# A change to a kernel

A Trainium2 kernel in Tile for eight cores. Each change is traced through the code before it is run; then its result is given, and at the end why.

## The inputs

From the reference program:

~~~python
D_MODEL = 1024
BATCH = 1
SEQ = 256
DEPTH = 1
D_MIX = D_MODEL
D_CONV = D_MIX // 2
D_ATTN = D_MIX - D_CONV
CONV_WIDTH = 3
ATTN_HEADS = 8
HEAD_DIM = D_ATTN // ATTN_HEADS
MOBA_BLOCK = 256
MOBA_TOPK = 3
Q_CHUNK = 128
D_PROJ = 3 * D_CONV + 3 * D_ATTN
PEER_HEADS = 8
PEER_NKEYS = 128
PEER_N = PEER_NKEYS * PEER_NKEYS
PEER_DKEY = 256
PEER_TOPK = 16
PEER_CHUNK = 128
EPS = 1e-6
NEG = -1e30
kernel_name = "hymba_conv_moba_peer_block"
_drawn_inputs = setup_float32
def setup_float32(seed: int = 0) -> dict:
    key = jax.random.key(0)
    ks = jax.random.split(key, 16)
    f32 = jnp.float32
    nrm = lambda k, shape, sc: jax.random.normal(k, shape, f32) * sc
    gain = lambda k, n: 1.0 + 0.02 * jax.random.normal(k, (DEPTH, n), f32)
    return {
        "x": jax.random.normal(ks[0], (BATCH, SEQ, D_MODEL), f32),
        "norm_mix_g": gain(ks[1], D_MODEL),
        "w_in": nrm(ks[2], (DEPTH, D_MODEL, D_PROJ), D_MODEL ** -0.5),
        "conv_w": nrm(ks[3], (DEPTH, CONV_WIDTH, D_CONV), CONV_WIDTH ** -0.5),
        "norm_conv_out_g": gain(ks[4], D_CONV),
        "norm_attn_out_g": gain(ks[5], D_ATTN),
        "w_out": nrm(ks[6], (DEPTH, D_MIX, D_MODEL), D_MIX ** -0.5),
        "norm_ffn_g": gain(ks[7], D_MODEL),
        "peer_w_query": nrm(ks[8], (DEPTH, D_MODEL, PEER_HEADS * PEER_DKEY), D_MODEL ** -0.5),
        "peer_sub_keys1": nrm(ks[9], (DEPTH, PEER_HEADS, PEER_NKEYS, PEER_DKEY // 2), (PEER_DKEY // 2) ** -0.5),
        "peer_sub_keys2": nrm(ks[10], (DEPTH, PEER_HEADS, PEER_NKEYS, PEER_DKEY // 2), (PEER_DKEY // 2) ** -0.5),
        "peer_down": nrm(ks[11], (DEPTH, PEER_N, D_MODEL), D_MODEL ** -0.5),
        "peer_up": nrm(ks[12], (DEPTH, PEER_N, D_MODEL), 0.5),
        "final_norm_g": 1.0 + 0.02 * jax.random.normal(ks[13], (D_MODEL,), f32),
    }
def setup_float32(seed=0):
    import zlib
    import numpy as np
    out = dict(_drawn_inputs(seed))
    spreads = {}
    factors = {}
    for name, (base, spread) in spreads.items():
        noise = np.random.default_rng([zlib.crc32(name.encode()), seed]).standard_normal(out[name].shape)
        drawn = base * np.exp(spread * noise) if base else spread * noise
        out[name] = __import__('jax').numpy.asarray(drawn.astype(out[name].dtype))
    for name, factor in factors.items():
        out[name] = (out[name] * factor).astype(out[name].dtype)
    return out
def setup_inputs():
    return {k: jnp.asarray(v).astype(jnp.bfloat16) for k, v in setup_float32(0).items()}
~~~

## The kernel

This version passes the check below. Lines that stand in the diff are not repeated here, as marked.

~~~python
import numpy as np
from concourse import mybir, bass
G8 = [list(range(8))]
A = mybir.AluOpType
AF = mybir.ActivationFunctionType
BF = mybir.dt.bfloat16
F32 = mybir.dt.float32
U32 = mybir.dt.uint32
I32 = mybir.dt.int32
X = mybir.AxisListType.X
EPS = 1e-6
NEG = -1e30
def input_shard_spec():
# ... lines 14 to 19 stand in the diff
        "peer_sub_keys2": (None, c, None, None),
        "peer_down": (None, c, None),
        "peer_up": (None, c, None),
    }
def kernel(tc, ins, outs):
    nc = tc.nc
    V, S, P, T = nc.vector, nc.scalar, nc.gpsimd, nc.tensor
    out = outs[0]
    with tc.sbuf_pool(name="sb", bufs=1) as pool, tc.psum_pool(name="ps", bufs=2) as pp:
        def sb(name, shape, dt=BF, tag=None):
            return pool.tile(list(shape), dt, name=name, tag=tag or name)
        def psD(name="psd", dt=F32, n=512):
            return pp.tile([128, n], dt, name=name, tag="D")
        def psS(name="pss", dt=F32, n=512):
            return pp.tile([128, n], dt, name=name, tag="S")
        def psG(name="psg", dt=F32, n=512):
# ... lines 36 to 50 stand in the diff
        for s, base in enumerate([1536, 2048, 2560, 512, 1024, 0]):
            nc.sync.dma_start(
                out=w[:, :, s, :],
                in_=wi[:, bass.ds(pid * 64 + base, 64)].rearrange("(a p) f -> p a f", p=128),
# ... lines 55 to 85 stand in the diff
        V.tensor_scalar(identf[:], dmat[:], 128.0, None, A.is_equal)
        ident = sb("ident", [128, 128])
        V.tensor_copy(ident[:], identf[:])
        d16 = sb("d16", [128, 128], I32)
        V.tensor_scalar(d16[:], dmat[:], 15, None, A.bitwise_and)
        m16 = sb("m16", [128, 128], F32)
        V.tensor_scalar(m16[:], d16[:], 0.0, None, A.is_equal)
        cmask = sb("cmask", [128, 128])
        V.tensor_scalar(cmask[:], dmat[:], 128.0, NEG, A.is_gt, A.mult)
        onesf = sb("onesf", [128, 128], F32)
# ... lines 96 to 113 stand in the diff
        P.iota(iorep[:], pattern=[[1, 128], [0, 16]], base=0, channel_multiplier=0, allow_small_or_imprecise_dtypes=True)
# ... lines 115 to 163 stand in the diff
            S.activation(rstd[:], lnx[:], AF.Exp, scale=-0.5)
            diag = sb("diag", [128, 2, 128], F32)
            rps = psS("rps")
            for tt in range(2):
                V.tensor_scalar(diag[:, tt, :], identf[:], rstd[:, tt : tt + 1], None, A.mult)
# ... lines 169 to 217 stand in the diff
            for k in range(8):
                T.matmul(bps[0:64, 0:256], w[:, k, 5, :], xT[:, k, :], start=(k == 0), stop=(k == 7))
            hS = sb("hS", [64, 256], F32)
            u = sb("u", [64, 258], F32)
            V.memset(u[:, 0:2], 0.0)
            cS = sb("cS", [64, 256], F32)
            bS = sb("bS", [64, 256], F32)
# ... lines 225 to 290 stand in the diff
            ktp = psS("ktp", BF, 1024)
            kyT = sb("kyT", [128, 2, 128])
# ... lines 293 to 304 stand in the diff
            vt = sb("vt", [128, 2, 2, 16], F32)
# ... lines 306 to 312 stand in the diff
                A.bitwise_and, A.bitwise_or,
            )
            for tt in range(2):
                for hf in range(2):
                    i = tt * 2 + hf
                    V.max(vt[:, tt, hf, 0:8], sE[:, i, :])
            for tt in range(2):
                for hf in range(2):
                    i = tt * 2 + hf
                    V.match_replace(tmp[:, i, :], vt[:, tt, hf, 0:8], sE[:, i, :], -3.0e38)
            for tt in range(2):
# ... lines 324 to 333 stand in the diff
            NC = 76
            cand = sb("cand", [128, 2, NC], F32)
            code = sb("code", [128, 2, NC], U32)
            vd4 = vd[:].rearrange("p (a b) k -> p a b k", a=2)
            off = 0
            for k0, k1, n2 in ((0, 1, 16), (1, 4, 8), (4, 16, 3)):
                n1 = k1 - k0
                sh = [128, 2, n1, n2]
                for dst, src, op in ((cand, vd4, A.add), (code, cd[:], A.bitwise_or)):
                    V.tensor_tensor(
                        dst[:, :, off : off + n1 * n2].rearrange("p a (b c) -> p a b c", b=n1),
                        src[:, :, 0, k0:k1].unsqueeze(3).broadcast_to(sh),
                        src[:, :, 1, 0:n2].unsqueeze(2).broadcast_to(sh),
                        op,
                    )
                off += n1 * n2
            cm = sb("cm", [128, 2, NC], F32)
            V.scalar_tensor_tensor(cm[:].bitcast(U32), cand[:].bitcast(U32), 0xFFFFC000, code[:], A.bitwise_and, A.bitwise_or)
            cm2 = sb("cm2", [128, 2, NC], F32)
            tv = sb("tv", [128, 2, 16], F32)
            for tt in range(2):
                V.max(tv[:, tt, 0:8], cm[:, tt, :])
            for tt in range(2):
                V.match_replace(cm2[:, tt, :], tv[:, tt, 0:8], cm[:, tt, :], -3.0e38)
            for tt in range(2):
                V.max(tv[:, tt, 8:16], cm2[:, tt, :])
            pk = sb("pk", [128, 16, 2, 3])
            tb = sb("tb", [128, 2, 16], F32)
            V.tensor_scalar(tb[:].bitcast(U32), tv[:].bitcast(U32), 0xFFFFC000, 0x2000, A.bitwise_and, A.bitwise_or)
            dd = sb("dd", [128, 2, 16], F32)
            V.tensor_tensor(dd[:], tb[:], tb[:, :, 0:1].broadcast_to([128, 2, 16]), A.subtract)
            th = sb("th", [128, 2, 16], F32)
            S.activation(th[:], dd[:], AF.Tanh, scale=0.5)
            ci = sb("ci", [128, 2, 2, 16], U32)
            V.tensor_scalar(ci[:, :, 0, :], tv[:].bitcast(U32), 7, 0x7F, A.logical_shift_right, A.bitwise_and)
            V.tensor_scalar(ci[:, :, 1, :], tv[:].bitcast(U32), 0x7F, None, A.bitwise_and)
            V.tensor_copy(pk[:, :, :, 0:2].rearrange("p k a q -> p a q k"), ci[:])
            den = sb("den", [128, 2, 16], F32)
            V.tensor_scalar(den[:], th[:], -1.0, 1.0, A.mult, A.add)
            rden = sb("rden", [128, 2, 16], F32)
            V.reciprocal(rden[:], den[:])
            ee = sb("ee", [128, 2, 16], F32)
            V.scalar_tensor_tensor(ee[:], th[:], 1.0, rden[:], A.add, A.mult)
            zz = sb("zz", [128, 2], F32)
# ... lines 378 to 401 stand in the diff
                for q in range(3):
                    lhs = ev3[:].rearrange("p r (k z) -> p (r k) z", z=6)[:, :, tt * 3 + q]
                    T.matmul(slp[:, q * 16 : q * 16 + 16], lhs, selc[:], start=True, stop=True)
                hk = sb(f"hk{tt}", [128, 3, 16])
                V.tensor_copy(hk[:].rearrange("p a b -> p (a b)"), slp[:, 0:48])
                eq1 = sb(f"eq1{tt}", [128, 128, 16], tag="eq1")
                av = sb(f"av{tt}", [128, 128, 16], tag=("t1", "av1")[tt])
                bv = sb(f"bv{tt}", [128, 128, 16], tag=("t0", "t2")[tt])
                bc = lambda q: hk[:, q, :].unsqueeze(1).broadcast_to([128, 128, 16])
                V.tensor_tensor(bv[:], iorep[:], bc(1), A.is_equal)
                V.tensor_tensor(eq1[:], iorep[:], bc(0), A.is_equal)
                V.tensor_tensor(av[:], eq1[:], bc(2), A.mult)
                gs = sb(f"gs{tt}", [128, 128, 16], tag=("t3", "gs1")[tt])
                for j4 in range(4):
                    gp = psG("gp")
                    for j in range(4):
                        jj = 4 * j4 + j
                        T.matmul(gp[:, j * 128 : j * 128 + 128], bv[:, :, jj], av[:, :, jj], start=True, stop=True)
                    dst = gs[:, :, 4 * j4 : 4 * j4 + 4].rearrange("p i j -> p j i")
                    src = gp[:].rearrange("p (j i) -> p j i", j=4)
                    if j4 % 2:
                        V.tensor_copy(dst, src)
# ... lines 424 to 454 stand in the diff
                fr = psS("fr")
                T.matmul(fr[:, 0:1], m16[:], fsq[:], start=True, stop=True)
                fl = sb(f"fl{tt}", [128, 1], F32)
                frs = sb(f"frs{tt}", [128, 1], F32)
                S.activation(fl[:], fr[:, 0:1], AF.Ln, bias=eps[:], scale=1.0 / 1024)
                S.activation(frs[:], fl[:], AF.Exp, scale=-0.5)
                fo.append(sb(f"fo{tt}", [128, 128]))
                V.scalar_tensor_tensor(fo[tt][:], fp[:, 0:128], frs[:, 0:1], gfin[:], A.mult, A.mult)
                send(evf[tt][:], fo[tt][:], repeat="R (b p) f -> S (R p) (b f)", sizes={"p": 16, "b": 8})
                nc.sync.dma_start(out=out[0, tt * 128 : tt * 128 + 128, :], in_=evf[tt][:])
~~~

## The check

Each version is built for the chip and then run in the instruction-level simulator with its race detector on. The run must end, and the outputs must be finite and agree with the reference within bounds. A version can fail by a data race, a semaphore race, a deadlock, NaN or inf, wrong values, a read of memory that it has not written, or a refusal by the build. The simulator fills memory that was never written with NaN and refuses most reads of bytes that still belong to an earlier tile. Tile gives a tile its slot at its first write; tiles of one tag take their slots in the order in which the code first writes them, while other ready work may be reordered; a deadlock over slots is found when the kernel is built.

## Change 1, to the kernel above

~~~diff
--- before.py
+++ after.py
@@ -14,6 +14,9 @@
     c = ("core_a", "core_b", "hbm")
     return {
         "conv_w": (None, None, c),
+        "norm_ffn_g": (None, c),
+        "norm_attn_out_g": (None, c),
+        "norm_conv_out_g": (None, c),
         "w_out": (None, None, c),
         "peer_w_query": (None, None, c),
         "peer_sub_keys1": (None, c, None, None),
@@ -36,15 +39,19 @@
             return pp.tile([128, n], dt, name=name, tag="G")
         def psO(name="pso", dt=F32, n=512):
             return pp.tile([128, n], dt, name=name, tag="O")
+        SY, DA = mybir.DependencyClass.Sync, mybir.DependencyReason.DATA
+        def gate(later, first):
+            tc.add_manual_dep(later.ins, first.ins.name, mybir.DependencyInfo(SY, DA), reason="pace the weight loads")
         xs = sb("xs", [128, 2, 1024], tag="t0")
         x = ins["x"][0]
-        nc.sync.dma_start(out=xs[:, 0, :], in_=x[0:128, :])
-        nc.scalar.dma_start(out=xs[:, 1, :], in_=x[128:256, :])
-        grow = sb("grow", [24, 128])
-        nc.scalar.dma_start(out=grow[0:8, :], in_=ins["norm_mix_g"][0].rearrange("(a b) -> a b", a=8))
-        nc.scalar.dma_start(out=grow[8:16, :], in_=ins["norm_ffn_g"][0].rearrange("(a b) -> a b", a=8))
-        nc.scalar.dma_start(out=grow[16:24, 0:64], in_=ins["norm_attn_out_g"][0].rearrange("(a b) -> a b", a=8))
-        nc.scalar.dma_start(out=grow[16:24, 64:128], in_=ins["norm_conv_out_g"][0].rearrange("(a b) -> a b", a=8))
+        for h in range(2):
+            for tt in range(2):
+                (nc.sync, nc.scalar)[tt].dma_start(
+                    out=xs[:, tt, h * 512 : h * 512 + 512], in_=x[tt * 128 : tt * 128 + 128, h * 512 : h * 512 + 512]
+                )
+        grow = sb("grow", [8, 128])
+        nc.scalar.dma_start(out=grow[:], in_=ins["norm_mix_g"][0].rearrange("(a b) -> a b", a=8))
+        S.preload_act_table_set("natural_log_exp_and_others")
         pid = nc.sync.partition_id()
         wi = ins["w_in"][0]
         w = sb("w", [128, 8, 6, 64], tag="t3")
@@ -55,31 +62,42 @@
             )
         cw = sb("cw", [64, 3])
         nc.sync.dma_start(out=cw[:], in_=ins["conv_w"][0].rearrange("k c -> c k"))
-        wo = sb("wo", [128, 8, 128])
-        wod = ins["w_out"][0]
-        nc.sync.dma_start(out=wo[0:64], in_=wod[512:1024, :].rearrange("(a p) f -> p a f", p=64))
-        nc.sync.dma_start(out=wo[64:128], in_=wod[0:512, :].rearrange("(a p) f -> p a f", p=64))
+        gsm = sb("gsm", [128, 3])
+        nc.sync.dma_start(out=gsm[:, 0:1], in_=ins["norm_ffn_g"][0].unsqueeze(1))
+        nc.sync.dma_start(out=gsm[0:64, 1:2], in_=ins["norm_attn_out_g"][0].unsqueeze(1))
+        nc.sync.dma_start(out=gsm[0:64, 2:3], in_=ins["norm_conv_out_g"][0].unsqueeze(1))
         xsl = sb("xsl", [128, 2, 128])
         nc.sync.dma_start(out=xsl[:], in_=x[:, bass.ds(pid * 128, 128)].rearrange("(a p) f -> p a f", p=128))
+        wo = sb("wo", [64, 2, 8, 128], tag="gs1")
+        wod = ins["w_out"][0]
+        nc.sync.dma_start(out=wo[:, 1], in_=wod[0:512, :].rearrange("(a p) f -> p a f", p=64))
+        nc.sync.dma_start(out=wo[:, 0], in_=wod[512:1024, :].rearrange("(a p) f -> p a f", p=64))
         keys = sb("keys", [128, 2, 128])
         nc.sync.dma_start(out=keys[:, 0, :], in_=ins["peer_sub_keys1"][0, 0])
         nc.sync.dma_start(out=keys[:, 1, :], in_=ins["peer_sub_keys2"][0, 0])
         dn = [sb(f"dn{i}", [128, 2, 1024]) for i in range(8)]
         dnd = ins["peer_down"][0].rearrange("(a p) f -> p a f", p=128)
-        for i in range(8):
-            nc.sync.dma_start(out=dn[i][:], in_=dnd[:, 2 * i : 2 * i + 2, :])
-        wq = sb("wq", [128, 8, 256])
-        nc.sync.dma_start(out=wq[:], in_=ins["peer_w_query"][0].rearrange("(a p) f -> p a f", p=128))
+        wq = sb("wq", [128, 8, 256], tag="t2")
         up = sb("up", [128, 16, 1024])
         upd = ins["peer_up"][0].rearrange("(a p) f -> p a f", p=128)
-        for i in range(8):
-            nc.sync.dma_start(out=up[:, 2 * i : 2 * i + 2, :], in_=upd[:, 2 * i : 2 * i + 2, :])
+        def load_dn(i):
+            return nc.sync.dma_start(out=dn[i][:], in_=dnd[:, 2 * i : 2 * i + 2, :])
+        def load_up(i):
+            return nc.sync.dma_start(out=up[:, 2 * i : 2 * i + 2, :], in_=upd[:, 2 * i : 2 * i + 2, :])
+        load_dn(0)
+        nc.sync.dma_start(out=wq[:], in_=ins["peer_w_query"][0].rearrange("(a p) f -> p a f", p=128))
+        g1 = [load_dn(1), load_dn(2)]
+        g2 = [load_dn(i) for i in (3, 4, 5, 6, 7)] + [load_up(i) for i in (0, 1, 2)]
         gfin = sb("gfin", [128, 128])
+        gfd = ins["final_norm_g"].rearrange("(b f) -> b f", b=8)
         for b in range(8):
-            nc.sync.dma_start(
-                out=gfin[16 * b : 16 * b + 16, :],
-                in_=ins["final_norm_g"][128 * b : 128 * b + 128].unsqueeze(0).broadcast_to([16, 128]),
-            )
+            g2.append(nc.sync.dma_start(out=gfin[16 * b : 16 * b + 16], in_=gfd[b : b + 1].broadcast_to([16, 128])))
+        g3 = [load_up(i) for i in (3, 4, 5, 6, 7)]
+        wz = sb("wz", [128, 256])
+        V.memset(wz[:], 0.0)
+        for i in range(14):
+            wps = psO("wps")
+            T.matmul(wps[:, 0:256], wz[:, 0:128], wz[:], start=True, stop=True)
         dmat = sb("dmat", [128, 128], I32)
         P.iota(dmat[:], pattern=[[1, 128]], base=128, channel_multiplier=-1)
         identf = sb("identf", [128, 128], F32)
@@ -96,18 +114,8 @@
         V.memset(onesf[:], 1.0)
         eps = sb("eps", [128, 1], F32)
         V.memset(eps[:], EPS)
-        blk = sb("blk", [128, 2])
-        V.memset(blk[:], 0.0)
-        V.memset(blk[0:64, 0:1], 1.0)
-        V.memset(blk[64:128, 1:2], 1.0)
         onec = sb("onec", [128, 1])
         V.memset(onec[:], 1.0)
-        blki = sb("blki", [16, 128], I32)
-        P.iota(blki[:], pattern=[[1, 2], [0, 64]], base=0, channel_multiplier=1)
-        blkj = sb("blkj", [16, 128], I32)
-        V.tensor_scalar(blkj[:], blki[:], 1, None, A.bitwise_and)
-        blk16 = sb("blk16", [16, 128], F32)
-        V.tensor_scalar(blk16[:], blkj[:], 0.0, None, A.is_equal)
         iow = sb("iow", [128, 4, 128], I32)
         P.iota(iow[:], pattern=[[0, 4], [1, 128]], base=0, channel_multiplier=0)
         iorep = sb("iorep", [128, 128, 16])
@@ -115,49 +123,55 @@
         voff = sb("voff", [128, 2, 2], F32)
         V.memset(voff[:], 0.0)
         V.memset(voff[:, :, 0:1], 0.25)
-        xpad = [sb(f"xpad{i}", [128, 1152]) for i in range(2)]
-        for i in range(2):
-            P.memset(xpad[i][:], 0.0)
+        idpad = sb("idpad", [128, 1024])
+        P.memset(idpad[:], 0.0)
         pidv = nc.vector.partition_id()
         selc = sb("selc", [128, 16])
         V.tensor_copy(selc[:], ident[:, bass.ds(pidv * 16, 16)])
-        every1 = sb("every1", [128, 8, 256])
-        rows1 = sb("rows1", [16, 256], F32)
+        V.tensor_copy(idpad[:, bass.ds(pidv * 128, 128)], ident[:])
+        evC = sb("evC", [64, 8, 256])
+        evA = sb("evA", [64, 8, 256])
+        rowsC = sb("rowsC", [8, 256], F32)
+        rowsA = sb("rowsA", [8, 256], F32)
         xg = sb("xg", [128, 8, 256])
         rows2 = sb("rows2", [8, 256], F32)
-        xown = sb("xown", [128, 8, 2, 16])
         ev3 = sb("ev3", [128, 8, 96])
         ge = [sb(f"ge{i}", [128, 8, 256]) for i in range(2)]
-        red = [sb(f"red{i}", [128, 8, 128]) for i in range(2)]
+        red = [[sb(f"red{i}{n}", [128, 8, 64]) for n in range(2)] for i in range(2)]
         evf = [sb(f"evf{i}", [128, 1024]) for i in range(2)]
-        bufs = [every1, rows1, xg, rows2, xown, ev3, *ge, *red, *evf]
-        with tc.collective(replica_groups=G8, shared_outs=[b[:] for b in bufs], sems=12) as cc:
+        bufs = [evC, evA, rowsC, rowsA, xg, rows2, ev3, *ge, *red[0], *red[1], *evf]
+        with tc.collective(replica_groups=G8, shared_outs=[b[:] for b in bufs], sems=len(bufs)) as cc:
             sems = list(cc.sems)
             def send(dst, src, **kw):
                 s = sems.pop(0)
                 inc = cc.remote_dma_broadcast_einops(dst, src, remote_sem=s, **kw)
                 cc.wait_inc(s, inc, acquire=[dst])
             gps = psS("gps", BF, 1024)
-            T.transpose(gps[:, 0:24], grow[:], ident[0:24, 0:24])
-            gT = sb("gT", [128, 24], F32)
-            V.tensor_copy(gT[:], gps[:, 0:24])
+            T.transpose(gps[:, 0:8], grow[:], ident[0:8, 0:8])
+            gT = sb("gT", [128, 8], F32)
+            V.tensor_copy(gT[:], gps[:, 0:8])
+            gf = sb("gf", [128, 3], F32)
+            V.tensor_copy(gf[:, 0:1], gsm[:, 0:1])
+            V.tensor_copy(gf[0:64, 1:3], gsm[0:64, 1:3])
             xT = sb("xT", [128, 8, 256], tag="t1")
             for h in range(2):
-                pt = psD("xtp", BF, 1024)
-                pv = pt[:].rearrange("p (k t) -> p k t", k=4)
-                for tt in range(2):
-                    for k in range(4):
-                        kk = 4 * h + k
-                        T.transpose(pv[:, k, tt * 128 : tt * 128 + 128], xs[:, tt, kk * 128 : kk * 128 + 128], ident[:])
-                if h == 0:
-                    V.tensor_tensor(xT[:, 0:4, :], pv, gT[:, 0:4].unsqueeze(2).broadcast_to([128, 4, 256]), A.mult)
-                else:
-                    for k in range(4):
-                        S.activation(xT[:, 4 + k, :], pv[:, k, :], AF.Copy, scale=gT[:, 4 + k : 5 + k])
+                for c in range(2):
+                    pt = (psD if c == 0 else psG)("xtp", BF, 1024)
+                    pv = pt[:, 0:512].rearrange("p (k t) -> p k t", k=2)
+                    kk = 4 * h + 2 * c
+                    for tt in range(2):
+                        for k in range(2):
+                            T.transpose(pv[:, k, tt * 128 : tt * 128 + 128], xs[:, tt, (kk + k) * 128 : (kk + k) * 128 + 128], ident[:])
+                    if c == 0:
+                        V.tensor_tensor(xT[:, kk : kk + 2, :], pv, gT[:, kk : kk + 2].unsqueeze(2).broadcast_to([128, 2, 256]), A.mult)
+                    else:
+                        for k in range(2):
+                            S.activation(xT[:, kk + k, :], pv[:, k, :], AF.Copy, scale=gT[:, kk + k : kk + k + 1])
             ssq = sb("ssq", [128, 2], F32)
-            junk = sb("junk", [128, 1024])
-            for tt in range(2):
-                S.activation(junk[:], xs[:, tt, :], AF.Square, accum_out=ssq[:, tt : tt + 1])
+            junk = sb("junk", [128, 1024], tag="ob1")
+            junk2 = sb("junk2", [128, 1024], tag="ob0")
+            S.activation(junk[:], xs[:, 0, :], AF.Square, accum_out=ssq[:, 0:1])
+            V.tensor_tensor_reduce(junk2[:], xs[:, 1, :], xs[:, 1, :], 1.0, 0.0, A.mult, A.add, ssq[:, 1:2])
             lnx = sb("lnx", [128, 2], F32)
             rstd = sb("rstd", [128, 2], F32)
             S.activation(lnx[:], ssq[:], AF.Ln, bias=eps[:], scale=1.0 / 1024)
@@ -169,49 +183,55 @@
                 T.matmul(rps[:, tt * 128 : tt * 128 + 128], onesf[:], diag[:, tt, :], start=True, stop=True)
             rx = sb("rx", [128, 256], F32)
             V.tensor_copy(rx[:], rps[:, 0:256])
+            rs8 = sb("rs8", [128, 2], F32)
+            V.tensor_scalar(rs8[:], rstd[:], 0.125, None, A.mult)
             qk = psG("qk")
             for k in range(8):
                 T.matmul(qk[:, 0:256], w[:, k, 0:2, :], xT[:, k, :], start=(k == 0), stop=(k == 7))
             qT = sb("qT", [64, 256])
             kT = sb("kT", [64, 256])
-            V.tensor_tensor(qT[:], qk[0:64, 0:256], rx[0:64, :], A.mult)
+            S.activation(qT[:], qk[0:64, 0:256], AF.Copy)
             V.tensor_tensor(kT[:], qk[64:128, 0:256], rx[64:128, :], A.mult)
-            vps = psO("vps")
-            for tt in range(2):
-                for k in range(8):
-                    T.matmul(vps[:, tt * 64 : tt * 64 + 64], xT[:, k, tt * 128 : tt * 128 + 128], w[:, k, 2, :], start=(k == 0), stop=(k == 7))
-            vv = sb("vv", [128, 2, 64])
-            for tt in range(2):
-                S.activation(vv[:, tt, :], vps[:, tt * 64 : tt * 64 + 64], AF.Copy, scale=rstd[:, tt : tt + 1])
-            mT = sb("mT", [128, 256])
+            mA = sb("mA", [64, 256])
             rmax = sb("rmax", [128, 2], F32)
             nb = sb("nb", [128, 2], F32)
             rsum = sb("rsum", [128, 2], F32)
             rinv = sb("rinv", [128, 2], F32)
             pr = sb("pr", [128, 2, 256])
             pn = sb("pn", [128, 2, 256])
-            sps = psG("sps")
-            for qt in range(2):
+            spt = [psG("sps0"), psO("sps1")]
+            for qt in (1, 0):
                 n = 128 * (qt + 1)
-                sv = sps[:, qt * 256 : qt * 256 + n]
+                sv = spt[qt][:, 0:n]
                 T.matmul(sv, qT[:, qt * 128 : qt * 128 + 128], kT[:, 0:n], start=True, stop=False)
-                T.matmul(sps[:, qt * 256 + n - 128 : qt * 256 + n], ident[:], cmask[:], start=False, stop=True)
+                T.matmul(spt[qt][:, n - 128 : n], ident[:], cmask[:], start=False, stop=True)
                 V.reduce_max(rmax[:, qt : qt + 1], sv, axis=X)
-                V.tensor_scalar(nb[:, qt : qt + 1], rmax[:, qt : qt + 1], -0.125, None, A.mult)
-                S.activation(pr[:, qt, 0:n], sv, AF.Exp, bias=nb[:, qt : qt + 1], scale=0.125, accum_out=rsum[:, qt : qt + 1])
+                V.scalar_tensor_tensor(nb[:, qt : qt + 1], rmax[:, qt : qt + 1], -1.0, rs8[:, qt : qt + 1], A.mult, A.mult)
+                S.activation(pr[:, qt, 0:n], sv, AF.Exp, bias=nb[:, qt : qt + 1], scale=rs8[:, qt : qt + 1], accum_out=rsum[:, qt : qt + 1])
                 V.reciprocal(rinv[:, qt : qt + 1], rsum[:, qt : qt + 1])
                 V.tensor_scalar(pn[:, qt, 0:n], pr[:, qt, 0:n], rinv[:, qt : qt + 1], None, A.mult)
+            vps = psS("vps")
+            for tt in range(2):
+                for k in range(8):
+                    T.matmul(vps[:, tt * 64 : tt * 64 + 64], xT[:, k, tt * 128 : tt * 128 + 128], w[:, k, 2, :], start=(k == 0), stop=(k == 7))
+            vv = sb("vv", [128, 2, 64])
+            for tt in range(2):
+                S.activation(vv[:, tt, :], vps[:, tt * 64 : tt * 64 + 64], AF.Copy, scale=rstd[:, tt : tt + 1])
             ptp = psO("ptp", BF, 1024)
-            T.transpose(ptp[:, 0:128], pn[:, 0, 0:128], ident[:])
+            pT = sb("pT", [128, 384])
             T.transpose(ptp[:, 128:256], pn[:, 1, 0:128], ident[:])
             T.transpose(ptp[:, 256:384], pn[:, 1, 128:256], ident[:])
-            pT = sb("pT", [128, 384])
+            T.transpose(ptp[:, 0:128], pn[:, 0, 0:128], ident[:])
             V.tensor_copy(pT[:], ptp[:, 0:384])
             ops = psG("ops")
             T.matmul(ops[0:64, 0:256], vv[:, 0, :], pT[:, 0:256], start=True, stop=False)
             T.matmul(ops[0:64, 128:256], vv[:, 1, :], pT[:, 256:384], start=False, stop=True)
-            S.activation(mT[0:64, :], ops[0:64, 0:256], AF.Copy)
-            chp = psO("chp")
+            mAi = V.tensor_scalar(mA[:], ops[0:64, 0:256], gf[0:64, 1:2], None, A.mult)
+            sqA = sb("sqA", [64, 256])
+            S.activation(sqA[:], ops[0:64, 0:256], AF.Square)
+            for d in g1:
+                gate(d, mAi)
+            chp = psD("chp")
             for k in range(8):
                 T.matmul(chp[:, 0:256], w[:, k, 3:5, :], xT[:, k, :], start=(k == 0), stop=(k == 7))
             bps = psS("bps")
@@ -225,66 +245,77 @@
             V.tensor_tensor(hS[:], chp[64:128, 0:256], rx[64:128, :], A.mult)
             V.tensor_tensor(cS[:], chp[0:64, 0:256], rx[0:64, :], A.mult)
             V.tensor_tensor(bS[:], bps[0:64, 0:256], rx[0:64, :], A.mult)
-            P.tensor_tensor(u[:, 2:258], cS[:], hS[:], A.mult)
+            V.tensor_tensor(u[:, 2:258], cS[:], hS[:], A.mult)
             cwf = sb("cwf", [64, 3], F32)
             V.tensor_copy(cwf[:], cw[:])
             y0 = sb("y0", [64, 256], F32)
             V.tensor_scalar(y0[:], u[:, 0:256], cwf[:, 0:1], None, A.mult)
-            y1 = sb("y1", [64, 256], F32)
-            V.scalar_tensor_tensor(y1[:], u[:, 1:257], cwf[:, 1:2], y0[:], A.mult, A.add)
-            y2 = sb("y2", [64, 256], F32)
-            V.scalar_tensor_tensor(y2[:], u[:, 2:258], cwf[:, 2:3], y1[:], A.mult, A.add)
-            V.tensor_tensor(mT[64:128, :], y2[:], bS[:], A.mult)
-            send(every1[:], mT[:], repeat="R p f -> S p R f")
-            msq = sb("msq", [128, 256])
-            V.tensor_tensor(msq[:], mT[:], mT[:], A.mult)
-            r1p = psS("r1p")
-            T.matmul(r1p[0:2, 0:256], blk[:], msq[:], start=True, stop=True)
-            r1 = sb("r1", [2, 256], F32)
-            V.tensor_copy(r1[:], r1p[0:2, 0:256])
-            send(rows1[:], r1[:], repeat="R p f -> S (R p) f")
-            wog = sb("wog", [128, 8, 128])
-            V.tensor_tensor(wog[:], wo[:], gT[:, 16:24].unsqueeze(2).broadcast_to([128, 8, 128]), A.mult)
-            s1p = psS("s1p")
-            T.matmul(s1p[:, 0:256], blk16[:], rows1[:], start=True, stop=True)
-            ln1 = sb("ln1", [128, 256], F32)
-            ry = sb("ry", [128, 256])
-            S.activation(ln1[:], s1p[:, 0:256], AF.Ln, bias=eps[:], scale=1.0 / 512)
-            S.activation(ry[:], ln1[:], AF.Exp, scale=-0.5)
-            mn = sb("mn", [128, 8, 256], tag="t2")
-            x1p = psG("x1p")
-            for tt in range(2):
-                T.matmul(x1p[:, tt * 128 : tt * 128 + 128], xsl[:, tt, :], ident[:], start=(tt == 0), stop=False)
-            for h in range(4):
-                V.tensor_tensor(mn[:, 2 * h : 2 * h + 2, :], every1[:, 2 * h : 2 * h + 2, :], ry[:].unsqueeze(1).broadcast_to([128, 2, 256]), A.mult)
-                for r in (2 * h, 2 * h + 1):
-                    T.matmul(x1p[:, 0:256], wog[:, r, :], mn[:, r, :], start=False, stop=(r == 7))
-            fg = sb("fg", [128, 1], F32)
+            V.scalar_tensor_tensor(y0[:], u[:, 1:257], cwf[:, 1:2], y0[:], A.mult, A.add)
+            V.scalar_tensor_tensor(y0[:], u[:, 2:258], cwf[:, 2:3], y0[:], A.mult, A.add)
+            V.tensor_tensor(y0[:], y0[:], bS[:], A.mult)
+            mC = sb("mC", [64, 256])
+            S.activation(mC[:], y0[:], AF.Copy, scale=gf[0:64, 2:3])
+            sqC = sb("sqC", [64, 256])
+            S.activation(sqC[:], y0[:], AF.Square)
+            def row(name, sq, n):
+                rp = psS(name + "p")
+                T.matmul(rp[0:1, 0:256], onec[0:n, :], sq[:], start=True, stop=True)
+                rr = sb(name, [1, 256], F32)
+                V.tensor_copy(rr[:], rp[0:1, 0:256])
+                return rr
+            def rms_bcast(name, rows, count):
+                sp = psS(name + "p")
+                T.matmul(sp[:, 0:256], onesf[0:8, :], rows[:], start=True, stop=True)
+                ln = sb(name + "l", [128, 256], F32, tag="lnr")
+                r = sb(name, [128, 256], F32)
+                S.activation(ln[:], sp[:, 0:256], AF.Ln, bias=eps[:], scale=1.0 / count)
+                S.activation(r[:], ln[:], AF.Exp, scale=-0.5)
+                return r
+            send(evC[:], mC[:], repeat="R p f -> S p R f")
+            send(rowsC[:], row("rwC", sqC, 64)[:], repeat="R p f -> S (R p) f")
+            send(evA[:], mA[:], repeat="R p f -> S p R f")
+            send(rowsA[:], row("rwA", sqA, 64)[:], repeat="R p f -> S (R p) f")
+            xlp = psO("xlp")
+            for tt in range(2):
+                T.matmul(xlp[:, tt * 128 : tt * 128 + 128], xsl[:, tt, :], ident[:], start=True, stop=True)
+            xl = sb("xl", [128, 256], F32)
+            S.activation(xl[:], xlp[:, 0:256], AF.Copy)
+            rC = rms_bcast("rC", rowsC, 512)
+            pC = psG("pC")
+            for r in range(8):
+                T.matmul(pC[:, 0:256], wo[:, 1, r, :], evC[:, r, :], start=(r == 0), stop=(r == 7))
+            tC = sb("tC", [128, 256], F32)
+            tX = tC
+            tG = sb("tG", [128, 256], F32)
+            V.tensor_tensor(tC[:], pC[:, 0:256], rC[:], A.mult)
+            V.tensor_tensor(tX[:], tC[:], xl[:], A.add)
+            V.tensor_scalar(tG[:], tX[:], gf[:, 0:1], None, A.mult)
+            rA = rms_bcast("rA", rowsA, 512)
+            pA = psG("pA")
+            for r in range(8):
+                T.matmul(pA[:, 0:256], wo[:, 0, r, :], evA[:, r, :], start=(r == 0), stop=(r == 7))
+            tA = sb("tA", [128, 256], F32)
+            V.tensor_tensor(tA[:], pA[:, 0:256], rA[:], A.mult)
+            x1g = sb("x1g", [128, 256])
+            x1gi = V.scalar_tensor_tensor(x1g[:], tA[:], gf[:, 0:1], tG[:], A.mult, A.add)
+            for d in g2:
+                gate(d, x1gi)
+            send(xg[:], x1g[:], repeat="R p f -> S p R f")
+            x1 = sb("x1", [128, 256], F32)
+            V.tensor_tensor(x1[:], tA[:], tX[:], A.add)
+            sq2 = sb("sq2", [128, 256])
+            S.activation(sq2[:], x1[:], AF.Square)
+            send(rows2[:], row("rw2", sq2, 128)[:], repeat="R p f -> S (R p) f")
             x1s = sb("x1s", [128, 256])
-            x1g = sb("x1g", [128, 256])
-            sq2 = sb("sq2", [128, 256])
-            fgr = sb("fgr", [128, 1], F32)
-            V.tensor_copy(fgr[:], gT[:, bass.ds(pidv + 8, 1)])
-            V.tensor_scalar(x1g[:], x1p[:, 0:256], fgr[:, 0:1], None, A.mult)
-            S.activation(sq2[:], x1p[:, 0:256], AF.Square)
-            send(xg[:], x1g[:], repeat="R p f -> S p R f")
-            r2p = psS("r2p")
-            T.matmul(r2p[0:1, 0:256], onec[:], sq2[:], start=True, stop=True)
-            r2 = sb("r2", [1, 256], F32)
-            V.tensor_copy(r2[:], r2p[0:1, 0:256])
-            send(rows2[:], r2[:], repeat="R p f -> S (R p) f")
-            S.activation(x1s[:], x1p[:, 0:256], AF.Copy)
-            send(
-                xown[:].rearrange("p r a j -> p (r a) j"),
-                x1s[:].rearrange("p (a s j) -> p a s j", a=2, s=8),
-                rearrange="R p a S j -> S p (R a) j",
-            )
-            s2p = psS("s2p")
-            T.matmul(s2p[:, 0:256], onesf[0:8, :], rows2[:], start=True, stop=True)
-            ln2 = sb("ln2", [128, 256], F32)
-            rf = sb("rf", [128, 256])
-            S.activation(ln2[:], s2p[:, 0:256], AF.Ln, bias=eps[:], scale=1.0 / 1024)
-            S.activation(rf[:], ln2[:], AF.Exp, scale=-0.5)
+            S.activation(x1s[:], x1[:], AF.Copy)
+            rf = rms_bcast("rf", rows2, 1024)
+            rcp = psS("rcp")
+            for tt in range(2):
+                T.matmul(rcp[:, tt : tt + 1], rows2[:, tt * 128 : tt * 128 + 128], onesf[0:8, 0:1], start=True, stop=True)
+            rcl = sb("rcl", [128, 2], F32)
+            rfc = sb("rfc", [128, 2], F32)
+            S.activation(rcl[:], rcp[:, 0:2], AF.Ln, bias=eps[:], scale=1.0 / 1024)
+            S.activation(rfc[:], rcl[:], AF.Exp, scale=-0.5)
             h2 = sb("h2", [128, 8, 256])
             for h in range(4):
                 V.tensor_tensor(h2[:, 2 * h : 2 * h + 2, :], xg[:, 2 * h : 2 * h + 2, :], rf[:].unsqueeze(1).broadcast_to([128, 2, 256]), A.mult)
@@ -293,12 +324,14 @@
             for hf in range(2):
                 T.transpose(ktp[:, hf * 128 : hf * 128 + 128], keys[:, hf, :], ident[:])
             V.tensor_copy(kyT[:].rearrange("p a b -> p (a b)"), ktp[:, 0:256])
-            qp = psS("qp")
             qr = sb("qr", [128, 2, 256])
+            ql = sb("ql", [128, 2, 256])
             for hf in range(2):
+                qp = psG("qp")
                 for k in range(8):
-                    T.matmul(qp[:, hf * 256 : hf * 256 + 256], wq[:, k, hf * 128 : hf * 128 + 128], h2[:, k, :], start=(k == 0), stop=(k == 7))
-                V.tensor_copy(qr[:, hf, :], qp[:, hf * 256 : hf * 256 + 256])
+                    T.matmul(qp[:, 0:256], wq[:, k, hf * 128 : hf * 128 + 128], xg[:, k, :], start=(k == 0), stop=(k == 7))
+                S.activation(qr[:, hf, :], qp[:, 0:256], AF.Copy)
+                V.tensor_tensor(ql[:, hf, :], qp[:, 0:256], qr[:, hf, :], A.subtract)
             scp = psS("scp")
             sE = sb("sE", [128, 4, 128], F32)
             tmp = sb("tmp", [128, 4, 128], F32)
@@ -306,7 +339,8 @@
             for tt in range(2):
                 for hf in range(2):
                     i = tt * 2 + hf
-                    T.matmul(scp[:, i * 128 : i * 128 + 128], qr[:, hf, tt * 128 : tt * 128 + 128], kyT[:, hf, :], start=True, stop=True)
+                    T.matmul(scp[:, i * 128 : i * 128 + 128], qr[:, hf, tt * 128 : tt * 128 + 128], kyT[:, hf, :], start=True, stop=False)
+                    T.matmul(scp[:, i * 128 : i * 128 + 128], ql[:, hf, tt * 128 : tt * 128 + 128], kyT[:, hf, :], start=False, stop=True)
             V.scalar_tensor_tensor(
                 sE[:].rearrange("p a b -> p (a b)").bitcast(U32),
                 scp[:].bitcast(U32), 0xFFFFFF80, iow[:].rearrange("p a b -> p (a b)").bitcast(U32),
@@ -324,10 +358,13 @@
                 for hf in range(2):
                     i = tt * 2 + hf
                     V.max(vt[:, tt, hf, 8:16], tmp[:, i, :])
+            vs = sb("vs", [128, 2, 2, 16], F32)
+            for tt in range(2):
+                V.tensor_scalar(vs[:, tt], vt[:, tt], rfc[:, tt : tt + 1], None, A.mult)
             vmo = sb("vmo", [128, 2, 2], F32)
-            V.tensor_tensor(vmo[:], vt[:, :, :, 0], voff[:], A.add)
+            V.tensor_tensor(vmo[:], vs[:, :, :, 0], voff[:], A.add)
             vd = sb("vd", [128, 4, 16], F32)
-            V.tensor_tensor(vd[:], vt[:].rearrange("p a b k -> p (a b) k"), vmo[:].rearrange("p a b -> p (a b)").unsqueeze(2).broadcast_to([128, 4, 16]), A.subtract)
+            V.tensor_tensor(vd[:], vs[:].rearrange("p a b k -> p (a b) k"), vmo[:].rearrange("p a b -> p (a b)").unsqueeze(2).broadcast_to([128, 4, 16]), A.subtract)
             cd = sb("cd", [128, 2, 2, 16], U32)
             V.tensor_scalar(cd[:, :, 0, :], vt[:, :, 0, :].bitcast(U32), 0x7F, 7, A.bitwise_and, A.logical_shift_left)
             V.tensor_scalar(cd[:, :, 1, :], vt[:, :, 1, :].bitcast(U32), 0x7F, None, A.bitwise_and)
@@ -378,24 +415,10 @@
             V.reduce_sum(zz[:], ee[:], axis=X)
             rz = sb("rz", [128, 2], F32)
             V.reciprocal(rz[:], zz[:])
-            V.tensor_tensor(pk[:, :, :, 2].rearrange("p k a -> p a k"), ee[:], rz[:].unsqueeze(2).broadcast_to([128, 2, 16]), A.mult)
+            pki = V.tensor_tensor(pk[:, :, :, 2].rearrange("p k a -> p a k"), ee[:], rz[:].unsqueeze(2).broadcast_to([128, 2, 16]), A.mult)
+            for d in g3:
+                gate(d, pki)
             send(ev3[:], pk[:].rearrange("p k a q -> p (k a q)"), repeat="R p f -> S p R f")
-            for e in range(16):
-                tp = psD("tp", BF, 1024)
-                for k in range(8):
-                    T.transpose(tp[:, k * 128 : k * 128 + 128], dn[e // 2][:, e % 2, k * 128 : k * 128 + 128], ident[:])
-                dst = dn[e // 2][:, e % 2, :]
-                if e % 2:
-                    S.activation(dst, tp[:], AF.Copy)
-                else:
-                    V.tensor_copy(dst, tp[:])
-            gel = sb("gel", [128, 16, 256])
-            for e2 in range(8):
-                dp = psD("dp")
-                for e in range(2):
-                    for k in range(8):
-                        T.matmul(dp[:, e * 256 : e * 256 + 256], dn[e2][:, e, k * 128 : k * 128 + 128], h2[:, k, :], start=(k == 0), stop=(k == 7))
-                S.activation(gel[:, 2 * e2 : 2 * e2 + 2, :].rearrange("p a b -> p (a b)"), dp[:], AF.Gelu)
             hT = [sb(f"hT{i}", [128, 16, 128]) for i in range(2)]
             for tt in range(2):
                 slp = psS("slp")
@@ -424,31 +447,46 @@
                     else:
                         S.activation(dst, src, AF.Copy)
                 send(ge[tt][:], gs[:].rearrange("p (s a) j -> p s (a j)", s=8), rearrange="R p S f -> S p R f")
+            for e in range(16):
+                tp = psD("tp", BF, 1024)
+                for k in range(8):
+                    T.transpose(tp[:, k * 128 : k * 128 + 128], dn[e // 2][:, e % 2, k * 128 : k * 128 + 128], ident[:])
+                dst = dn[e // 2][:, e % 2, :]
+                if e % 2:
+                    S.activation(dst, tp[:], AF.Copy)
+                else:
+                    V.tensor_copy(dst, tp[:])
+            gel = sb("gel", [128, 16, 256])
+            for e2 in range(8):
+                dp = psD("dp")
+                for e in range(2):
+                    for k in range(8):
+                        T.matmul(dp[:, e * 256 : e * 256 + 256], dn[e2][:, e, k * 128 : k * 128 + 128], h2[:, k, :], start=(k == 0), stop=(k == 7))
+                S.activation(gel[:, 2 * e2 : 2 * e2 + 2, :].rearrange("p a b -> p (a b)"), dp[:], AF.Gelu)
+            S.preload_act_table_set("natural_log_exp_and_others")
             fo = []
             for tt in range(2):
-                V.tensor_tensor(
-                    hT[tt][:].rearrange("p a (r j) -> p a r j", r=8),
-                    gel[:, :, tt * 128 : tt * 128 + 128].rearrange("p a (r j) -> p a r j", r=8),
-                    ge[tt][:].rearrange("p r (a j) -> p a r j", a=16),
-                    A.mult,
-                )
-                po = [psO(f"po{tt}{n}") for n in range(2)]
-                for e in range(16):
-                    for n in range(2):
-                        T.matmul(po[n][:], hT[tt][:, e, :], up[:, e, n * 512 : n * 512 + 512], start=(e == 0), stop=(e == 15))
+                po = [(psO, psD)[tt](f"po{tt}{n}") for n in range(2)]
+                for q in range(4):
+                    V.tensor_tensor(
+                        hT[tt][:, 4 * q : 4 * q + 4, :].rearrange("p a (r j) -> p a r j", r=8),
+                        gel[:, 4 * q : 4 * q + 4, tt * 128 : tt * 128 + 128].rearrange("p a (r j) -> p a r j", r=8),
+                        ge[tt][:].rearrange("p r (a j) -> p a r j", a=16)[:, 4 * q : 4 * q + 4],
+                        A.mult,
+                    )
+                fp = psS("fp")
+                fv = fp[:, 0:128].rearrange("p (n f) -> p n f", n=2)
                 ob = sb(f"ob{tt}", [128, 1024])
-                V.tensor_copy(ob[:, 0:512], po[0][:])
-                S.activation(ob[:, 512:1024], po[1][:], AF.Copy)
-                send(red[tt][:], ob[:], rearrange="R (S p) (b f) -> S (b p) R f", sizes={"p": 16, "b": 8})
-                P.tensor_copy(
-                    xpad[tt][:].rearrange("p (b q) -> p b q", q=144)[:, :, 0:16],
-                    xown[:, :, tt, :],
-                )
-                fp = psS("fp")
-                for b in range(8):
-                    T.matmul(fp[:, 0:128], xpad[tt][:, b * 128 : b * 128 + 128], ident[:], start=(b == 0), stop=False)
-                for r in range(8):
-                    T.matmul(fp[:, 0:128], ident[:], red[tt][:, r, :], start=False, stop=(r == 7))
+                for n in range(2):
+                    T.matmul(po[n][:], x1s[:, tt * 128 : tt * 128 + 128], idpad[:].rearrange("p (b n f) -> p n b f", b=8, n=2)[:, n], start=True, stop=False)
+                    for e in range(16):
+                        T.matmul(po[n][:], hT[tt][:, e, :], up[:, e, :].rearrange("p (b n f) -> p n b f", b=8, n=2)[:, n], start=False, stop=(e == 15))
+                    V.tensor_copy(ob[:, n * 512 : n * 512 + 256], po[n][:, 0:256])
+                    S.activation(ob[:, n * 512 + 256 : n * 512 + 512], po[n][:, 256:512], AF.Copy)
+                    send(red[tt][n][:], ob[:, n * 512 : n * 512 + 512], rearrange="R (S p) (b f) -> S (b p) R f", sizes={"p": 16, "b": 8})
+                for n in range(2):
+                    for r in range(8):
+                        T.matmul(fv[:, n, :], ident[:], red[tt][n][:, r, :], start=(r == 0), stop=(r == 7))
                 fsq = sb(f"fsq{tt}", [128, 1], F32)
                 fj = sb(f"fj{tt}", [128, 128])
                 S.activation(fj[:], fp[:, 0:128], AF.Square, accum_out=fsq[:])
~~~

### Trace

**1. Inventory, in diff order.**
- Spec: three gains become per-core shards (128, 64 and 64 values).
- Loads: `xs` in four pieces; `grow` [8,128]; `gsm` [128,3]; `wo` [64,2,8,128] on tag `gs1`; `wq` on tag `t2`; `dn`, `up` and `gfin` loads gated by manual dependencies; 14 warm-up matmuls on tag O.
- Constants: `blk*` and `xpad` go; `idpad` arrives with a runtime-offset write.
- Collective: `evC`, `evA`, `rowsC`, `rowsA`, four `red`; `xown` goes; `sems=len(bufs)`.
- Norm: `xT` pieces on tags D and G; `junk` and `junk2` on `ob1` and `ob0`.
- Attention: raw `qT`, the scale moved into the exp; `mA`; `chp` on D.
- Mixer: `mC`, row sums, `pC`, `pA`, `x1g`, `x1`, `rfc`.
- PEER: queries from `xg`, residual `ql`, `vs`; the `dn` transposes and gelu move after the `ge` sends.
- Tail: residual through `idpad`, `red` split by `n`, `po` on O or D.

**2. Do the semaphores count out?** `bufs`: evC, evA, rowsC, rowsA, xg, rows2 make 6, ev3 7, ge 9, red 13, evf 15. Sends: four in the mixer, xg and rows2 (6), ev3 (7), ge twice (9), red 2×2 (13), evf twice (15). Each `sems.pop(0)` is used once, in an order that is the same on all cores, so no two transfers share a semaphore.

**3. Can the gates close a cycle?** `g1` (dn 1, 2) waits for `mAi`, which needs xs, w, grow and the attention gain, all loaded by ungated DMAs. `g2` waits for `x1gi`, which needs wo, xsl and the peers' evC and evA. `g3` waits for `pki`, which needs keys and wq; wq is ungated and traced before g1. Nothing upstream of a gate instruction reads dn 1–7, up or gfin. Across cores, the evA and rowsA sends depend on no gated load. The gates are acyclic, although they name instructions traced later than the DMAs.

**4. Shared SBUF slots.** `gs1`: wo is 2·8·128·2 = 4096 B, gs for tt=1 is 128·16·2 = 4096 B; the last reader of wo is `pA`, traced before gs. `t2`: wq is 4096 B, read by the qp matmuls, before bv for tt=1. `ob0` and `ob1`: the junk outputs are never read and precede the ob tiles. `t0`, `t1`, `t3` keep their order. `lnr` holds three logs in sequence, each read by its Exp before the next write. No later tile has to be written before an earlier one is freed.

**5. PSUM slots, four tags of two banks.** O: wps×14, sps1, ptp, xlp, po00, po01. The wps tiles have no reader, so each is free once its matmul ends. G: xtp, xtp, qk, sps0, ops, pC, pA, qp×2, gp. D: xtp, xtp, chp, tp, dp, po10, po11. S: gps, rps, vps, bps, rwCp, rwAp, rCp, rAp, rw2p, rfp, rcp, ktp, scp, slp, fp, fr. Does `rCp`, which waits on peers, stand before a row that the peers need? `rwAp` is first written before it, so both row sends go out first. Two live po tiles fit in two slots.

**6. Accumulation bits.** In `scp`, each i runs start=True, then the `ql` matmul with start=False; the next start clears the bank's bits when the earlier group has finished. `fv` does eight matmuls for n=0, then eight for n=1. The Trainium skill on PSUM says that `first_mm` clears bits and not data, so finished groups survive. `pC` and `pA` have their own tiles. The two score tiles are separate. Vector and Scalar both read po, qp and ops: different engines on one tile and bank, which the framework serialises.

**7. Attention algebra.** `qT` is raw and `kT` carries its rstd. Partition q of tile qt is token q, and `rs8[:, qt]` is rstd/8. Exp sees rs8·s − rs8·max, the old value. The causal −1e30 times a positive factor still underflows to 0. `vv` keeps rstd.

**8. Mixer.** The old wo[64:128] and mT[64:128] were convolution with rows 0:512; now `wo[:, 1]` holds those rows and meets evC. `wo[:, 0]` holds 512:1024 and meets evA. The gains are applied on the sending core, while `sqA` reads raw ops and `sqC` raw y0, so the RMS has no gain in it. K=64: both operands start at partition 0. `tX = tC` is an in-place add of xl; tC's product is not needed alone later. x1g = tA·g + (tC+xl)·g and x1 = tA + tX agree. `gf[64:128, 1:3]` is unwritten, but all reads of those columns use 0:64.

**9. PEER.** `qp` from xg lacks rf. `rcp[:, tt]` is rows2ᵀ·ones, a per-token sum on partitions, so `rfc` is the same factor. It is positive, so the top-16 per half is unchanged. `vs` is scaled before the two halves are combined with 0.25; `cd` still takes index bits from vt, not from the scaled values. `h2` still feeds gelu. `ql` holds the rounding residual of the query and improves precision.

**10. Tail.** `x1s[:, tt·128…]` is [feature, token]; times idpad it gives x1 at columns pid·128…; the other seven cores add zero, so the sum over R counts x1 once. For n, columns (b, f of 64) are taken alike from idpad and up. The send maps [128,512] to [(b p)=128, R, 64], which is `red[tt][n]` [128,8,64]. Column n·64+f of fp then matches gfin. hT quarters q=0..3 cover a=0..15 before the matmuls. idpad's Pool memset and the Vector write overlap, and the tracker orders them.

**11. Operand legality.** The moving operand `idpad…[:, n]` is [128,8,64] against an output of [128,512]. The product is 512, one bank, partition dim first. Whether the builder accepts unequal ranks is not printed; w already serves as a two-dimensional stationary slice. `tensor_tensor_reduce` has both inputs in SBUF at one quadrant. `preload_act_table_set` changes no data.

**12. Space.** evC and evA (+4096), idpad (+2048) and about 8 KiB of fp32 tiles are offset by xpad (−4608), wo and wq moved onto shared tags, wog, xown and junk. The net change is small.

**13. Weighing.** No fault was found. The riskiest new accesses are the rank-3 moving operand and the forward manual gates. The forecast is a pass, with some doubt left for a builder refusal.

Verdict before the run: it passes the check (chance of passing: 82 in 100).

### Result

The version passed the check.

## Why change 1 passed

A near version read memory that it had not written, or went out of bounds:

~~~text
concourse.bass_interp.WorkerFailure: Worker process crashed during simulation: 1 (exit code 1), 2 (exit code 1), 3 (exit code 1), 4 (exit code 1), 5 (exit code 1), 6 (exit code 1), 7 (exit code 1), 8 (exit code 1)
Worker 1 raised RuntimeError: Attempt to read data for sbuf tensor gsm_119 (id: 10) accessed memory that's partially uninitialized
(The other workers' errors are in this exception's `raised`, and on stderr.)
~~~

From that version to this one:

~~~diff
--- before.py
+++ after.py
@@ -152,5 +152,6 @@
             V.tensor_copy(gT[:], gps[:, 0:8])
             gf = sb("gf", [128, 3], F32)
-            V.tensor_copy(gf[:], gsm[:])
+            V.tensor_copy(gf[:, 0:1], gsm[:, 0:1])
+            V.tensor_copy(gf[0:64, 1:3], gsm[0:64, 1:3])
             xT = sb("xT", [128, 8, 256], tag="t1")
             for h in range(2):
~~~

The riskiest place is `gsm`, declared `sb("gsm", [128, 3])`. The loads write `gsm[:, 0:1]`, `gsm[0:64, 1:2]` and `gsm[0:64, 2:3]`. Partitions 64 to 127 of columns 1 and 2 are therefore never written.

The near version copied the whole tile with `V.tensor_copy(gf[:], gsm[:])`, and the message names a `gsm` tensor as "partially uninitialized". In this version `V.tensor_copy(gf[:, 0:1], gsm[:, 0:1])` and `V.tensor_copy(gf[0:64, 1:3], gsm[0:64, 1:3])` read exactly the written bytes.

The same hole now exists in `gf`, and every reader stays off it: `gf[0:64, 1:2]` for `mA`, `gf[0:64, 2:3]` for `mC`, and `gf[:, 0:1]` for `tG` and `x1g`.

The deciding rule is the check's own, that a `tensor_copy`'s read of memory never written is refused, and the message confirms it. Here no later line uses the unwritten values, so the full copy's fault lay in the read itself. A chip run of either version was not run.

The gates also form no cycle: `g1`, `g2` and `g3` wait for `mAi`, `x1gi` and `pki`. Their inputs come from sync-queue loads placed ahead of the gated ones, from the ungated scalar-queue loads of `xs` and `grow`, and, for `x1gi` and `pki`, from peers' sends that need no load of the same or a later gate.

The trace in hindsight. Step 8 comes closest to the deciding place: it notes that `gf[64:128, 1:3]` is unwritten and that the reads use `0:64`. It never asks the same about `gsm`, the source of the copy, where the near version failed, so this risk was closed only in half. Step 13 ranks other accesses as riskiest.

Recounted: 15 buffers and 15 sends, 4096 B on `gs1` and on `t2`, and 8·64 = 512 moving columns all agree.

The pass settles step 11's doubt about unequal ranks, which rested on unprinted builder behaviour, and the doubt about the forward gates. Step 12 was an estimate; the build found the space.

To carry over. When small loads of different heights are packed into one tile, compare the partitions and columns each load writes with those every copy reads, for the source tile as well as the copy.
